# Final output stage: column split of the last output quarter, and when VectorE scales the finished PSUM banks

A Trainium2 kernel in raw Bass, reviewed for correctness before it was run.

## The reference

~~~python
import math
import jax, jax.numpy as jnp
from jax import lax
import numpy as np
D_MODEL = 1024
BATCH = 1
SEQ = 256
DEPTH = 2
N_MIXERS = 2
N_META = 16
RMS_EPS = 1e-6
RET_HEADS = 4
RET_QK_DIM = D_MODEL // RET_HEADS
RET_V_DIM = 2 * D_MODEL // RET_HEADS
RET_CHUNK = 128
ROPE_BASE = 10000.0
LRU_WIDTH = D_MODEL
LRU_BLOCKS = 4
LRU_BLOCK_W = LRU_WIDTH // LRU_BLOCKS
LRU_C = 8.0
LRU_CONV_W = 4
LRU_CONV_LEFT = 2
FFN_HIDDEN = 3 * D_MODEL
FFN_CONV_W = 3
FFN_CONV_LEFT = 1
N_RET = (DEPTH + 1) // 2
N_LRU = DEPTH // 2
kernel_name = "hybrid_retention_rglru_convffn_encoder"
def rmsnorm(x, g):
    xf = x.astype(jnp.float32)
    y = xf * lax.rsqrt(jnp.mean(xf * xf, axis=-1, keepdims=True) + RMS_EPS)
    return (y * g.astype(jnp.float32)).astype(x.dtype)
def dwconv(x, w, b, left):
    K, C = w.shape
    y = lax.conv_general_dilated(
        x, w.astype(x.dtype)[:, None, :], window_strides=(1,),
        padding=[(left, K - 1 - left)], dimension_numbers=("NWC", "WIO", "NWC"),
        feature_group_count=C)
    return y + b.astype(x.dtype)
def rotary(x, pos):
    d = x.shape[-1]
    inv = ROPE_BASE ** (-jnp.arange(0, d, 2, dtype=jnp.float32) / d)
    ang = pos[:, None] * inv[None, :]
    cos = jnp.cos(ang)[None, :, None, :]
    sin = jnp.sin(ang)[None, :, None, :]
    x1, x2 = x[..., : d // 2], x[..., d // 2:]
    return jnp.concatenate([x1 * cos - x2 * sin, x2 * cos + x1 * sin], axis=-1)
def retention_one_direction(q, k, v, log_gamma, include_diag):
    B, H, Tp, dk = q.shape
    dv = v.shape[-1]
    C = RET_CHUNK
    N = Tp // C
    idx = jnp.arange(C, dtype=jnp.float32)
    diff = idx[:, None] - idx[None, :]
    mask = diff >= 0 if include_diag else diff > 0
    lg = log_gamma[:, None, None]
    intra_decay = jnp.where(mask[None], jnp.exp(lg * jnp.maximum(diff, 0.0)[None]), 0.0)
    q_decay = jnp.exp(log_gamma[:, None] * (idx + 1.0)[None])[..., None]
    k_decay = jnp.exp(log_gamma[:, None] * (C - 1.0 - idx)[None])[..., None]
    chunk_decay = jnp.exp(log_gamma * C)[:, None, None]
    def to_chunks(t):
        return t.reshape(B, H, N, C, t.shape[-1]).transpose(2, 0, 1, 3, 4)
    def body(R, inp):
        qc, kc, vc = inp
        s = jnp.einsum("bhid,bhjd->bhij", qc, kc) * intra_decay
        o = jnp.einsum("bhij,bhje->bhie", s, vc) + jnp.einsum("bhid,bhde->bhie", qc, R) * q_decay
        R = chunk_decay * R + jnp.einsum("bhjd,bhje->bhde", kc * k_decay, vc)
        return R, o
    R0 = jnp.zeros((B, H, dk, dv), jnp.float32)
    _, o = lax.scan(body, R0, (to_chunks(q), to_chunks(k), to_chunks(v)))
    return o.transpose(1, 2, 0, 3, 4).reshape(B, H, Tp, dv)
def retention_mixer(h, w_in, w_out, pos):
    B, T, _ = h.shape
    proj = h @ w_in
    q, k, v, g = jnp.split(proj, [D_MODEL, 2 * D_MODEL, 4 * D_MODEL], axis=-1)
    q = rotary(q.astype(jnp.float32).reshape(B, T, RET_HEADS, RET_QK_DIM), pos)
    k = rotary(k.astype(jnp.float32).reshape(B, T, RET_HEADS, RET_QK_DIM), pos) * (RET_QK_DIM ** -0.5)
    v = v.astype(jnp.float32).reshape(B, T, RET_HEADS, RET_V_DIM)
    pad = (-T) % RET_CHUNK
    def prep(t):
        return jnp.pad(t.transpose(0, 2, 1, 3), ((0, 0), (0, 0), (pad, 0), (0, 0)))
    q, k, v = prep(q), prep(k), prep(v)
    log_gamma = jnp.log1p(-jnp.exp2(-5.0 - jnp.arange(RET_HEADS, dtype=jnp.float32)))
    fwd = retention_one_direction(q, k, v, log_gamma, True)
    flip = lambda t: jnp.flip(t, axis=2)
    bwd = flip(retention_one_direction(flip(q), flip(k), flip(v), log_gamma, False))
    o = (fwd + bwd)[:, :, pad:].transpose(0, 2, 1, 3)
    mu = jnp.mean(o, axis=-1, keepdims=True)
    var = jnp.var(o, axis=-1, keepdims=True)
    o = ((o - mu) * lax.rsqrt(var + RMS_EPS)).reshape(B, T, RET_HEADS * RET_V_DIM)
    y = jax.nn.silu(g.astype(jnp.float32)) * o
    return y.astype(h.dtype) @ w_out
def rglru_one_direction(x, w_a, b_a, w_i, b_i, lam, reverse):
    B, T, R = x.shape
    xb = x.reshape(B, T, LRU_BLOCKS, LRU_BLOCK_W)
    ga = jnp.einsum("btnd,nde->btne", xb, w_a.astype(jnp.float32)).reshape(B, T, R) + b_a.astype(jnp.float32)
    gi = jnp.einsum("btnd,nde->btne", xb, w_i.astype(jnp.float32)).reshape(B, T, R) + b_i.astype(jnp.float32)
    r = jax.nn.sigmoid(ga)
    i = jax.nn.sigmoid(gi)
    log_a = -LRU_C * r * jax.nn.softplus(-lam.astype(jnp.float32))
    a = jnp.exp(log_a)
    u = jnp.sqrt(-jnp.expm1(2.0 * log_a)) * (i * x)
    def combine(e1, e2):
        a1, b1 = e1
        a2, b2 = e2
        return a1 * a2, a2 * b1 + b2
    _, hs = lax.associative_scan(combine, (a, u), reverse=reverse, axis=1)
    return hs
def rglru_mixer(h, w_in, conv_w, conv_b, w_a, b_a, w_i, b_i, lam, w_out):
    proj = h @ w_in
    gate, xr = jnp.split(proj, 2, axis=-1)
    xr = dwconv(xr, conv_w, conv_b, LRU_CONV_LEFT).astype(jnp.float32)
    y = (rglru_one_direction(xr, w_a[0], b_a[0], w_i[0], b_i[0], lam[0], False)
         + rglru_one_direction(xr, w_a[1], b_a[1], w_i[1], b_i[1], lam[1], True))
    y = y * jax.nn.gelu(gate.astype(jnp.float32), approximate=True)
    return y.astype(h.dtype) @ w_out
def conv_ffn(h, w_in, conv_w, conv_b, w_out):
    u = dwconv(h @ w_in, conv_w, conv_b, FFN_CONV_LEFT)
    val, gate = jnp.split(u, 2, axis=-1)
    return (jax.nn.gelu(gate, approximate=True) * val) @ w_out
def setup_inputs(seed: int = 0) -> dict:
    key = jax.random.key(seed)
    ks = jax.random.split(key, 20)
    D, R, F, NB, bw = D_MODEL, LRU_WIDTH, FFN_HIDDEN, LRU_BLOCKS, LRU_BLOCK_W
    nrm = jax.random.normal
    a0 = jax.random.uniform(ks[12], (N_LRU, 2, R), jnp.float32, 0.9, 0.999)
    p = a0 ** (1.0 / LRU_C)
    lam = jnp.log(p) - jnp.log1p(-p)
    return {
        "x": nrm(ks[0], (BATCH, SEQ, D), jnp.float32),
        "meta_tokens": nrm(ks[1], (N_META, D), jnp.float32),
        "norm_gains": 1.0 + 0.05 * nrm(ks[2], (DEPTH, 4, D), jnp.float32),
        "ret_w_in": nrm(ks[3], (N_RET, D, 6 * D), jnp.float32) * D ** -0.5,
        "ret_w_out": nrm(ks[4], (N_RET, 2 * D, D), jnp.float32) * (2 * D) ** -0.5,
        "lru_w_in": nrm(ks[5], (N_LRU, D, 2 * R), jnp.float32) * D ** -0.5,
        "lru_conv_w": nrm(ks[6], (N_LRU, LRU_CONV_W, R), jnp.float32) * LRU_CONV_W ** -0.5,
        "lru_conv_b": 0.01 * nrm(ks[7], (N_LRU, R), jnp.float32),
        "lru_w_a": nrm(ks[8], (N_LRU, 2, NB, bw, bw), jnp.float32) * bw ** -0.5,
        "lru_b_a": 0.01 * nrm(ks[9], (N_LRU, 2, R), jnp.float32),
        "lru_w_i": nrm(ks[10], (N_LRU, 2, NB, bw, bw), jnp.float32) * bw ** -0.5,
        "lru_b_i": 0.01 * nrm(ks[11], (N_LRU, 2, R), jnp.float32),
        "lru_lambda": lam,
        "lru_w_out": nrm(ks[13], (N_LRU, R, D), jnp.float32) * R ** -0.5,
        "ffn_w_in": nrm(ks[14], (DEPTH, D, 2 * F), jnp.float32) * D ** -0.5,
        "ffn_conv_w": nrm(ks[15], (DEPTH, FFN_CONV_W, 2 * F), jnp.float32) * FFN_CONV_W ** -0.5,
        "ffn_conv_b": 0.01 * nrm(ks[16], (DEPTH, 2 * F), jnp.float32),
        "ffn_w_out": nrm(ks[17], (DEPTH, F, D), jnp.float32) * F ** -0.5,
    }
def reference(x, meta_tokens, norm_gains, ret_w_in, ret_w_out, lru_w_in, lru_conv_w,
              lru_conv_b, lru_w_a, lru_b_a, lru_w_i, lru_b_i, lru_lambda, lru_w_out,
              ffn_w_in, ffn_conv_w, ffn_conv_b, ffn_w_out):
    B = x.shape[0]
    meta = jnp.broadcast_to(meta_tokens.astype(x.dtype)[None], (B, N_META, D_MODEL))
    h = jnp.concatenate([meta, x], axis=1)
    pos = jnp.arange(h.shape[1], dtype=jnp.float32)
    for i in range(DEPTH):
        g = norm_gains[i]
        j = i // N_MIXERS
        a = rmsnorm(h, g[0])
        if i % N_MIXERS == 0:
            m = retention_mixer(a, ret_w_in[j], ret_w_out[j], pos)
        else:
            m = rglru_mixer(a, lru_w_in[j], lru_conv_w[j], lru_conv_b[j], lru_w_a[j],
                            lru_b_a[j], lru_w_i[j], lru_b_i[j], lru_lambda[j], lru_w_out[j])
        h = h + rmsnorm(m, g[1])
        f = conv_ffn(rmsnorm(h, g[2]), ffn_w_in[i], ffn_conv_w[i], ffn_conv_b[i], ffn_w_out[i])
        h = h + rmsnorm(f, g[3])
    return h[:, N_META:]
_drawn_inputs = setup_inputs
def setup_inputs(seed=0):
    import zlib
    import numpy as np
    out = dict(_drawn_inputs(seed))
    spreads = {}
    factors = {'lru_b_a': 45.412, 'lru_b_i': 27.139, 'ffn_conv_b': 3.056}
    for name, (base, spread) in spreads.items():
        noise = np.random.default_rng([zlib.crc32(name.encode()), seed]).standard_normal(out[name].shape)
        drawn = base * np.exp(spread * noise) if base else spread * noise
        out[name] = __import__('jax').numpy.asarray(drawn.astype(out[name].dtype))
    for name, factor in factors.items():
        out[name] = (out[name] * factor).astype(out[name].dtype)
    return out
~~~

## The kernel before

This version passed the check below.

Parts that the change does not touch are left out, as marked.

~~~python
from contextlib import ExitStack
import concourse.bass as bass
from concourse import mybir
import numpy as np
F32 = mybir.dt.float32
F16 = mybir.dt.float16
ALU = mybir.AluOpType
ACTF = mybir.ActivationFunctionType
AX_X = mybir.AxisListType.X
P = 128
BANK = 512
EPS = 1e-6
W_SCALE = 2.0 ** 6
A_SCALE = 2.0 ** 4
UNSCALE = 1.0 / (W_SCALE * A_SCALE)
D = 1024
SEQ = 256
META = 16
T = SEQ + META
DT = D // P
HEADS = 4
FFN = 3 * D
FT = FFN // P
LRU_TAPS, LRU_LEFT = 4, 2
LRU_BLOCKS = 4
TOK_TILES = [(0, P), (P, P), (2 * P, T - 2 * P)]
NTT = len(TOK_TILES)
HEAD_V = 2 * D // HEADS
DECAY_W = 2 * P + T
KC = 8
CW = 512
SUB = 4
RET_IN = [3 * h for h in range(HEADS)]
RET_OUT = 3 * HEADS
FFN_CHUNKS = 2 * FFN // CW
FFN_OUT_K = FFN // (KC * P)
# ... lines 37 to 43 left out
CHUNKS = FFN1_OUT + 2 * FFN_OUT_K
PE_ORDER = (list(range(FFN0_OUT)) + FFN0_OUT_AT + [XR0, XR1, GT0, GT1, LRU_OUT, LRU_OUT + 1]
            + list(range(FFN1_IN, CHUNKS)))
RANK = {c: n for n, c in enumerate(PE_ORDER)}
RING = [c for c in PE_ORDER if c not in (FFN0_IN + 1, XR0, XR1, GT0, LRU_OUT + 1, FFN1_IN + 1)]
RING_RANK = {c: n for n, c in enumerate(RING)}
def ffn_out(layer, n):
    return FFN1_OUT + n if layer else FFN0_OUT_AT[n]
def used(c, q=SUB - 1):
    return SUB * RANK[c] + q + 1
def before(c):
    return RING[RING_RANK[c] - 2]
JOIN_ORDER = (2, 3, 0, 1, 4, 5, 6, 7)
SPLIT = T - 96
NORM_BASE = (0, DT, 3 * DT, 5 * DT)
PARTS = (slice(0, SPLIT), slice(SPLIT, T))
STAGGERED = (RET_OUT + 3, ffn_out(0, 2 * FFN_OUT_K - 1))
def freed(c, q):
    return used(before(c), SUB - 1 if before(c) in STAGGERED else q)
RET_OUT_ORDER = [(0, 0), (0, 1), (1, 0), (1, 1)]
_order = ([("pre", 0)] + [("head", h) for h in range(HEADS)] + [("post", 0, 0), ("post", 0, 1), ("pre", 1)]
          + [("post", 1, 0), ("post", 1, 1), ("pre", 2), ("post", 2), ("pre", 3)])
ESTIMATE = {which: n + 1 for n, which in enumerate(_order)}
MEAN = {which: n + 1 for n, which in enumerate(w for w in _order if w[0] != "head")}
Y_FFN = [HEADS, HEADS + FFN_CHUNKS + 4]
Y_LRU = HEADS + FFN_CHUNKS
LRU_PARS = 88
TOKEN_LOADS = [(0, 1), (1, 1), (2, 2), (4, 2), (6, 2)]
HALF = KC // 2 * CW
TOKEN_LOAD_OF = [n for n, (_, count) in enumerate(TOKEN_LOADS) for _ in range(count)]
# ... lines 74 to 77 left out
def build(nc, tokens, gains, lru_pars, ffn_pars, chunks, ident, rope, decay, out):
    ctx = ExitStack()
    with ctx:
        def sb(name, shape, dt=F32):
            return ctx.enter_context(nc.sbuf_tensor(name, shape, dt))
        def sem(name):
            return ctx.enter_context(nc.semaphore(name))
# ... lines 85 to 110 left out
        cpar = sb("cpar", [P, 2, FFN_CHUNKS, 16])
        fin_s = sb("fin_s", [P, 8, 2])
        lam = sb("lam", [P, 8, 16])
        spc = sb("spc", [P, 2, 16])
        work = sb("work", [P, 10 * 4 * T])
        work16 = sb("work16", [P, 14 * T + 6 * BANK], F16)
        off = 0
        def carve(*shape):
# ... lines 119 to 140 left out
        qk_lo = work16[:, 4 * T:8 * T].rearrange("p (a b) -> p a b", b=T)
        v_hi = work16[:, 8 * T:8 * T + 3 * BANK].rearrange("p (a b) -> p a b", b=BANK)
        v_lo = work16[:, 8 * T + 3 * BANK:8 * T + 6 * BANK].rearrange("p (a b) -> p a b", b=BANK)
        s_hi = work16[:, 8 * T + 6 * BANK:11 * T + 6 * BANK].rearrange("p (a b) -> p a b", b=T)
        s_lo = work16[:, 11 * T + 6 * BANK:14 * T + 6 * BANK].rearrange("p (a b) -> p a b", b=T)
        v_hi4, v_lo4 = [v.rearrange("p n (e m) -> p n e m", m=P) for v in (v_hi, v_lo)]
        def halves(v, x):
            return v.rearrange("p (g x) t -> p x g t", x=2)[:, x]
        R_HI, R_LO = 32, 64
# ... lines 150 to 163 left out
        y_hi_flat, y_lo_flat = [v.rearrange("p a b -> p (a b)") for v in (y_hi, y_lo)]
        y_hi_f32, y_lo_f32 = [v.bitcast(F32) for v in (y_hi_flat, y_lo_flat)]
        g0_place, g1_place = work[:, 0:2 * n_parts], work[:, 2 * n_parts:4 * n_parts]
        mT_flat = mT.rearrange("p a b -> p (a b)")
        tail16 = work[:, 4 * n_parts:5 * n_parts].bitcast(F16)
        l_place = work16[:, 2 * DT * T:3 * DT * T].bitcast(F32)
        lr = [quad(mT_flat, 0), quad(y_lo_f32, 2), quad(y_lo_f32, 1), quad(g0_place, 2)]
        li = [quad(mT_flat, 1), quad(y_hi_f32, 2), quad(y_hi_f32, 1), quad(l_place, 0)]
        la = [quad(g0_place, 0), quad(g0_place, 1), quad(decay_all, 1), quad(g1_place, 0)]
        x_raw = [sq[:, 4 * k:4 * k + 4, :] for k in range(2)]
        a_late = {2: quad(y_lo_f32, 2), 3: quad(y_hi_f32, 2)}
        regions = [work16[:, k * DT * T:(k + 1) * DT * T] for k in range(2)]
        xc_hi = [v[:, 0:4 * T].rearrange("p (a b) -> p a b", b=T) for v in regions]
        xc_lo = [v[:, 4 * T:8 * T].rearrange("p (a b) -> p a b", b=T) for v in regions]
        ggel = [v.bitcast(F32).rearrange("p (a b) -> p a b", b=T) for v in regions]
        third = (w_hi_third[:], decay_all.bitcast(F16)[:, 0:KC * CW])
        elsewhere = {GW0: (gw_hi[0], gw_lo[0]), GW1: (gw_hi[1], gw_lo[1]), XR0: (tail16, work16[:, 0:KC * CW]),
                     FFN0_IN + 1: third, XR1: third, FFN1_IN + 1: third,
                     GT0: (y_hi_flat[:, 0:KC * CW], y_lo_flat[:, 0:KC * CW]), LRU_OUT + 1: third}
        g_row = mT.rearrange("p a b -> p (a b)")[:, 0:D]
        fin = sq.rearrange("p a b -> p (a b)")[:, 0:2 * D].rearrange("p (a b) -> p a b", b=D)
        fin_sq = work[:, 0:BANK]
        off = 6 * 4 * T
        h_blocks = carve(DT, SEQ)
        h_rows = carve(2, D)
        assert off <= 10 * 4 * T
        ps = ctx.enter_context(nc.psum_tensor("ps", [P, 8, BANK], F32))
        X, Y = 0, 4
        GATE_SET = [X, Y, X, Y, Y, X, Y, X]
        STAT = X
        STAT_IN = [X + 3, X + 3, Y + 3, Y + 3]
        HEAD_BANKS = [(X, Y), (Y, X), (X, Y), (Y, X)]
        FULL = [X, Y]
        PART_BANK = [(Y, X), (X, Y)]
        FFN_BANKS = [(Y, X), (X, Y)]
        def part_mean(i, part, cols):
            return ps[:, PART_BANK[i][part], BANK // 2 + cols.start - PARTS[part].start:BANK // 2 + cols.stop - PARTS[part].start]
        def part_out(i, part, n):
            return ps[:, PART_BANK[i][part] + n, 0:PARTS[part].stop - PARTS[part].start]
        LAST = X + 2
        def gain(norm, dt):
            return gains_sb[:, norm * DT + dt:norm * DT + dt + 1]
        LC, LB, LBA, LBI, LL = 0, 32, 40, 56, 72
        def lpar(base, i):
            return par[:, base + i:base + i + 1]
        def tap_col(layer, j, tap, n):
            return cpar[:, layer, j, tap * 4 + n:tap * 4 + n + 1]
        x_landed = [sem(f"x_landed{j}") for j in range(len(TOKEN_LOADS))]
        first_landed = [sem(f"first_landed{j}") for j in range(3)]
        first_high = sem("first_high")
        first_low = sem("first_low")
        sq_pair = sem("sq_pair")
        ones_set = sem("ones_set")
        par_landed = sem("par_landed")
        table_landed = sem("table_landed")
        w_landed = [[sem(f"w_landed{s}_{j}") for j in range(2)] for s in range(2)]
        whi_made = sem("whi_made")
        wlo_made = sem("wlo_made")
        w_used = sem("w_used")
        bank_up = sem("bank_up")
        gain_ready = sem("gain_ready")
        par_raw = sem("par_raw")
        par_ready = sem("par_ready")
        lam_abs = sem("lam_abs")
        lam_exp = sem("lam_exp")
        eps_set = sem("eps_set")
        warm_set = sem("warm_set")
        ident_landed = sem("ident_landed")
        m_sq = sem("m_sq")
        m_scaled = sem("m_scaled")
        m_sq_b = sem("m_sq_b")
        m_part = sem("m_part")
        part_up = sem("part_up")
        part_added = sem("part_added")
        v_made = sem("v_made")
        h_new = sem("h_new")
        h_sq = sem("h_sq")
        sum_h = sem("sum_h")
        sum_m = sem("sum_m")
        ms_up = sem("ms_up")
        rs_est = sem("rs_est")
# ... lines 245 to 323 left out
        def _(sp):
# ... lines 325 to 371 left out
            load_ffn_in(FFN1_IN)
            for c in range(FFN1_OUT, CHUNKS):
                load(c)
            sp.wait_ge(h_new, 3 * DT)
            sp.dma_start(g_row, gains[1, 3, :].partition_broadcast(P)).then_inc(g_row_landed, 16)
            sp.wait_ge(blocks_made, 2)
            for f in range(4):
                for r in range(4):
                    for tt in range(2):
                        to = h_rows[r * 32:(r + 1) * 32, tt, :].rearrange("p (d g j) -> p d g j", g=4, j=32)
                        t0 = tt * P + r * 32
                        sp.dma_start(to[:, :, f, :], h_blocks[f * 32:(f + 1) * 32, :, t0:t0 + 32]).then_inc(rows_landed, 16)
            for b in range(4):
                sp.wait_ge(fin_out, b + 1)
                tt, half = b // 2, b % 2
                sp.dma_start(out[0, tt * P:(tt + 1) * P, half * BANK:(half + 1) * BANK],
                             fin[:, tt, half * BANK:(half + 1) * BANK]).then_inc(stored, 16)
            sp.wait_ge(stored, 64)
        @block.scalar
        def _(act):
            def prep(c, q, i=0):
# ... lines 393 to 398 left out
                elif c == GT0:
                    act.wait_ge(w_used, used(ffn_out(0, 2 * FFN_OUT_K - 2)))
                elif c == XR1:
                    act.wait_ge(w_used, used(FFN0_IN + 1))
                elif c == FFN1_IN + 1:
                    act.wait_ge(w_used, used(LRU_OUT + 1))
                elif c == LRU_OUT + 1:
                    act.wait_ge(w_used, used(XR1))
                elif c >= 2 and c not in elsewhere:
                    act.wait_ge(w_used, freed(c, q) + 2 * SUB * i)
                act.activation(part(0, c, q), flat(stage, c, q), ACTF.Copy, scale=W_SCALE).then_inc(whi_made, 1)
            def estimate(bank, t0, up, n_up, n):
                act.wait_ge(up, n_up)
                if n > 1:
                    act.wait_ge(rs_made, n - 1)
                act.activation(rs0[:, t0:T], ps[:, bank, t0:T], ACTF.Abs_reciprocal_sqrt,
                               bias=eps_sb[:, 0:1]).then_inc(rs_est, 1)
            def load_estimate_table():
# ... lines 417 to 448 left out
            def out_square(c, i, half, n, t0, q=SUB - 1):
                if c == LRU_OUT + 1 and n < 3:
                    act.wait_ge(bank_up, 3 * half + n + 1)
                elif n == 0 or half == 1 or c == LRU_OUT + 1:
                    act.wait_ge(w_used, used(c, n if c in STAGGERED else q))
                bank = FULL[i] if i < 2 else (X, Y)[half]
                act.activation(sq[:, half * 4 + n, t0:T], ps[:, bank + n, t0:T], ACTF.Square,
                               scale=UNSCALE).then_inc(m_sq, 1)
            def out_squares(c, i, half, t0, q=SUB - 1):
                for n in range(4):
                    out_square(c, i, half, n, t0, q)
            def part_square(c, i, part, n):
                if part == 0:
                    act.wait_ge(part_up, 4 * i + n + 1)
                else:
                    act.wait_ge(w_used, used(c, n))
                act.activation(sq[:, 4 + n, PARTS[part]], part_out(i, part, n), ACTF.Square,
                               scale=UNSCALE).then_inc(m_sq_b if part else m_sq, 1)
# ... lines 467 to 517 left out
            def head_squares(h):
                bank = HEAD_BANKS[h][0]
                act.wait_ge(o_up, h + 1)
                for n in range(4):
                    last = act.activation(osq[:, n, :], ps[:, bank + n, 0:T], ACTF.Square, scale=1.0 / A_SCALE ** 2)
                last.then_inc(o_sq, 1)
            for h in range(HEADS):
# ... lines 525 to 644 left out
            def gates(n):
                blk, d, s = n // 2, n % 2, GATE_SET[n]
                act.wait_ge(gates_up, n + 1)
                for to, base, first in ((lr, LBA, s), (li, LBI, s + 2)):
                    for m in range(2):
                        last = act.activation(to[blk][:, d, m, :], ps[:, first + m, 0:T], ACTF.Tanh,
                                              scale=UNSCALE / 2, bias=lpar(base, d * DT + 2 * blk + m))
                last.then_inc(r_out, 1)
            def pairs_of(blk):
# ... lines 654 to 731 left out
            out_squares(LRU_OUT + 1, 2, 0, T0_LRU_OUT, 1)
            out_scaled(0)
            out_square(LRU_OUT + 1, 2, 1, 0, T0_LRU_OUT)
            out_scaled(1)
            for n in range(1, 4):
                out_square(LRU_OUT + 1, 2, 1, n, T0_LRU_OUT)
            estimate(STAT, T0_LRU_OUT, ms_up, MEAN[("post", 2)], ESTIMATE[("post", 2)])
            norm_input(3, T0_LRU_OUT, (4, 6))
            prep(FFN1_IN + 1, 2)
            prep(FFN1_IN + 1, 3)
            estimate_input(3, T0_LRU_OUT)
            prep(FFN1_IN + 2, 0)
            prep(FFN1_IN + 2, 1)
            def fin_square(bank, cols, total, n_before):
                if n_before:
                    act.wait_ge(fin_sum, n_before)
                act.activation(fin_sq[:, cols], ps[:, bank, cols], ACTF.Square, scale=UNSCALE,
                               accum_out=total).then_inc(fin_sum, 1)
            def fin_estimate(tt, total, base, n_sum, n_base):
                act.wait_ge(fin_sum, n_sum)
                act.wait_ge(fin_base, n_base)
                act.activation(fin_s[:, 3, tt:tt + 1], total, ACTF.Abs_reciprocal_sqrt, scale=1.0 / D,
                               bias=base).then_inc(fin_est, 1)
            ffn_in(1, FFN1_IN)
            for n in range(2 * FFN_OUT_K):
                c = FFN1_OUT + n
                if c + 2 < CHUNKS:
                    for q in range(SUB):
                        if (n, q) not in ((0, 0), (0, 1)):
                            prep(c + 2, q)
                if n == 2 * FFN_OUT_K - 2:
                    load_estimate_table()
                if n == FFN_OUT_K:
                    for tt in range(2):
                        act.wait_ge(w_used, used(FFN1_OUT + FFN_OUT_K - 1))
                        fin_square(X + tt, slice(0, BANK), fin_s[:, 0, tt:tt + 1], tt)
            act.wait_ge(w_used, used(CHUNKS - 1, 0))
            fin_square(Y, slice(0, BANK), fin_s[:, 1, 0:1], 2)
            fin_estimate(0, fin_s[:, 1, 0:1], fin_s[:, 6, 0:1], 3, 1)
            act.wait_ge(w_used, used(CHUNKS - 1, 1))
            fin_square(Y + 1, slice(0, BANK // 2), fin_s[:, 1, 1:2], 3)
            act.wait_ge(w_used, used(CHUNKS - 1))
            fin_square(LAST, slice(BANK // 2, BANK), fin_s[:, 2, 1:2], 4)
            fin_estimate(1, fin_s[:, 2, 1:2], fin_s[:, 7, 1:2], 5, 2)
        @block.vector
        def _(dve):
            step = [0]
            def mark(ins):
                step[0] += 1
                ins.then_inc(dve_step, 1)
                return step[0]
            def after(n):
                dve.wait_ge(dve_step, n)
            def link(ins):
                after(mark(ins))
            def prep(c, q, i=0):
                dve.wait_ge(whi_made, SUB * c + q + 1 + 2 * SUB * i)
                if c in (GW0, GW1):
                    dve.wait_ge(fylo_made, FFN_CHUNKS)
                elif c >= 2 and c not in elsewhere:
                    dve.wait_ge(w_used, freed(c, q) + 2 * SUB * i)
                dve.scalar_tensor_tensor(out=part(1, c, q), in0=flat(stage, c, q), scalar=W_SCALE, in1=part(0, c, q),
                                         op0=ALU.mult, op1=ALU.subtract).then_inc(wlo_made, 1)
            def rsqrt(to, bank, t0, n):
                dve.wait_ge(rs_est, n)
                link(dve.tensor_tensor(rs1[:, t0:T], rs0[:, t0:T], rs0[:, t0:T], ALU.mult))
                link(dve.scalar_tensor_tensor(out=rs1[:, t0:T], in0=ps[:, bank, t0:T], scalar=EPS,
                                              in1=rs1[:, t0:T], op0=ALU.add, op1=ALU.mult))
                dve.scalar_tensor_tensor(out=to[:, t0:T], in0=rs1[:, t0:T], scalar=3.0, in1=rs0[:, t0:T],
                                         op0=ALU.subtract, op1=ALU.mult).then_inc(rs_made, 1)
                dve.wait_ge(rs_made, n)
            def rsqrt_input(i, t0):
                rsqrt(rs_in, STAT_IN[i], t0, ESTIMATE[("pre", i)])
            def norm_low(i, n, dt, t0):
                dve.wait_ge(ahi_made, NORM_BASE[i] + n + 1)
                dve.scalar_tensor_tensor(out=a_lo[:, dt, t0:T], in0=hT[:, dt, t0:T], scalar=gain(2 * i, dt),
                                         in1=a_hi[:, dt, t0:T], op0=ALU.mult,
                                         op1=ALU.subtract).then_inc(alo_made, 1)
            def out_scale(i, t0):
                for dt in range(4):
                    dve.wait_ge(m_sq, i * DT + dt + 1)
                    last = dve.tensor_scalar(mT[:, dt, t0:T], ps[:, FULL[i] + dt, t0:T], gain(2 * i + 1, dt), None,
                                             ALU.mult)
# ... lines 815 to 924 left out
            def v_evict(h):
                bank = HEAD_BANKS[h][0] if h else Y
                dve.wait_ge(w_used, used(RET_IN[h]))
                dve.transpose(v_blocks, ps[:, bank:bank + 4, 0:2 * P])
                dve.transpose(v_edge, ps[:, bank:bank + 4, T - 32:T]).then_inc(v_out, 1)
            def head_gated(h):
                bank = HEAD_BANKS[h][0]
                dve.wait_ge(g_silu, h + 1)
                dve.wait_ge(o_sq, h + 1)
                if h:
                    dve.wait_ge(ylo_made, h)
                dve.scalar_tensor_tensor(out=oT, in0=ps[:, bank:bank + 4, 0:T], scalar=-0.5 / A_SCALE, in1=gT,
                                         op0=ALU.mult, op1=ALU.mult).then_inc(o_gated, 1)
            def head_y(h):
# ... lines 939 to 979 left out
            for h in range(HEADS):
                c = RET_IN[h]
                A, G = HEAD_BANKS[h]
# ... lines 983 to 1007 left out
                rot = rotq.rearrange("p (g x) t -> p x g t", x=2)
                dve.wait_ge(w_used, used(c + 1))
                for x, op in ((0, ALU.subtract), (1, ALU.add)):
                    mark(dve.tensor_tensor(rot[:, x], qk[:, x], cos, ALU.mult))
# ... lines 1012 to 1028 left out
                if h:
                    v_halves()
                dve.wait_ge(w_used, used(c + 2))
                times_rs(gT, G).then_inc(g_out, 1)
                dve.wait_ge(s_up, h + 1)
# ... lines 1034 to 1083 left out
            def ffn_chunk(layer, first_in, j):
# ... lines 1085 to 1087 left out
                n0 = layer * FFN_CHUNKS + j
                dve.wait_ge(w_used, used(c))
                times_rs(u_in[b], s, t0).then_inc(u_out, 1)
                if (layer, j) != (0, 0):
# ... lines 1092 to 1129 left out
            def x_evict(k):
                dve.wait_ge(w_used, used((XR0, XR1)[k]))
                times_rs(x_raw[k], (X, Y)[k]).then_inc(x_out, 1)
            def x_tap(k, pair, tap):
# ... lines 1134 to 1191 left out
            def gate_evict(k):
                dve.wait_ge(w_used, used((GT0, GT1)[k]))
                times_rs(ggel[k], (X, Y)[k], T0_LRU_OUT).then_inc(gt_out, 1)
            def lru_y(blk, both):
# ... lines 1196 to 1233 left out
            lru_y(0, both[0])
            lru_y(1, both[1])
            gated[2] = gated_x(2)
            prep(LRU_OUT + 1, 0)
            gated[3] = gated_x(3)
            lru_q(2)
            lru_v(2, gated[2])
            lru_y_low(0)
            lru_y_low(1)
            gate_evict(1)
            lru_q(3)
            lru_v(3, gated[3])
            both[2] = lru_scan(2, lru_drive(2))
            lru_y(2, both[2])
            driven = lru_drive(3)
            lru_y_low(2)
            both[3] = lru_scan(3, driven)
            lru_y(3, both[3])
            prep(LRU_OUT + 1, 1)
            lru_y_low(3)
            prep(LRU_OUT + 1, 2)
            prep(LRU_OUT + 1, 3)
            prep(LRU_OUT + 2, 0)
            prep(LRU_OUT + 2, 1)
            dve.wait_ge(m_sq, 2 * DT + 4)
            link(dve.tensor_tensor(sq[:, 0:2, T0_LRU_OUT:T], sq[:, 0:2, T0_LRU_OUT:T], sq[:, 2:4, T0_LRU_OUT:T],
                                   ALU.add))
            dve.tensor_tensor(sq[:, 0, T0_LRU_OUT:T], sq[:, 0, T0_LRU_OUT:T], sq[:, 1, T0_LRU_OUT:T],
                              ALU.add).then_inc(sum_m, 1)
            prep(LRU_OUT + 2, 2)
            prep(LRU_OUT + 2, 3)
            residual(2, T0_LRU_OUT)
            prep(FFN1_IN + 1, 2)
            prep(FFN1_IN + 1, 3)
            rsqrt_input(3, T0_LRU_OUT)
            ffn_in(1, FFN1_IN)
            def fin_scale(bank, at, cols):
                dve.scalar_tensor_tensor(out=fin[:, at, cols], in0=ps[:, bank, cols.start % BANK:(cols.stop - 1) % BANK + 1],
                                         scalar=-UNSCALE / 2, in1=g_row[:, cols], op0=ALU.mult,
                                         op1=ALU.mult).then_inc(fin_m, 1)
            def final(tt, total, base, bank, cols, n_sum):
                ms, r0, t_, r = [fin_s[:, n, tt:tt + 1] for n in (4, 3, 5, 4)]
                dve.wait_ge(fin_sum, n_sum)
                link(dve.tensor_scalar(ms, total, 1.0 / D, base, ALU.mult, ALU.add))
                fin_scale(bank, tt, cols)
                dve.wait_ge(fin_est, tt + 1)
                link(dve.tensor_scalar(t_, ms, r0, r0, ALU.mult, ALU.mult))
                link(dve.scalar_tensor_tensor(out=r, in0=t_, scalar=3.0, in1=r0, op0=ALU.subtract, op1=ALU.mult))
                dve.wait_ge(fin_m, n_sum)
                for half in range(2):
                    cols = slice(half * BANK, (half + 1) * BANK)
                    dve.scalar_tensor_tensor(out=fin[:, tt, cols], in0=fin[:, tt, cols], scalar=r,
                                             in1=h_rows[:, tt, cols], op0=ALU.mult,
                                             op1=ALU.add).then_inc(fin_out, 1)
            def transposed(half):
                four = slice(4 * half, 4 * half + 4)
                dve.transpose(h_blocks[:, four, :], hT[:, four, META:T]).then_inc(blocks_made, 1)
            for n in range(2 * FFN_OUT_K):
                c = FFN1_OUT + n
                if c + 2 < CHUNKS:
                    for q in range(SUB):
                        prep(c + 2, q)
                if n < 2:
                    transposed(n)
                if n == FFN_OUT_K:
                    dve.wait_ge(g_row_landed, 16)
                    for tt in range(2):
                        dve.wait_ge(fin_sum, tt + 1)
                        fin_scale(X + tt, tt, slice(0, BANK))
                    dve.tensor_scalar(fin_s[:, 6, :], fin_s[:, 0, :], 1.0 / D, EPS, ALU.mult,
                                      ALU.add).then_inc(fin_base, 1)
            dve.wait_ge(fin_base, 1)
            dve.wait_ge(rows_landed, 32 * 16)
            final(0, fin_s[:, 1, 0:1], fin_s[:, 6, 0:1], Y, slice(BANK, 2 * BANK), 3)
            dve.wait_ge(fin_sum, 4)
            dve.tensor_scalar(fin_s[:, 7, 1:2], fin_s[:, 1, 1:2], 1.0 / D, fin_s[:, 6, 1:2], ALU.mult,
                              ALU.add).then_inc(fin_base, 1)
            fin_scale(Y + 1, 1, slice(BANK, BANK + BANK // 2))
            dve.wait_ge(fin_base, 2)
            final(1, fin_s[:, 2, 1:2], fin_s[:, 7, 1:2], LAST, slice(BANK + BANK // 2, 2 * BANK), 5)
        @block.gpsimd
        def _(pool):
            step = [0]
            def link(ins):
                step[0] += 1
                ins.then_inc(pool_step, 1)
                pool.wait_ge(pool_step, step[0])
            def sum_parts(i):
                pool.wait_ge(m_sq, i * DT + 2)
                ins = pool.tensor_tensor(sq_sum[:], sq[:, 0, :], sq[:, 1, :], ALU.add)
                for dt in (2, 3):
                    link(ins)
                    pool.wait_ge(m_sq, i * DT + dt + 1)
                    ins = pool.tensor_tensor(sq_sum[:], sq_sum[:], sq[:, dt, :], ALU.add)
                ins.then_inc(sum_m, 1)
                pool.wait_ge(sum_m, 2 * i + 1)
                cols = PARTS[1]
                for n in range(3):
                    if n:
                        link(ins)
                    pool.wait_ge(m_sq_b, 4 * i + n + 1)
                    ins = pool.tensor_tensor(sq_sum[:, cols], sq_sum[:, cols], sq[:, 4 + n, cols], ALU.add)
                ins.then_inc(sum_m, 1)
            for n, size in enumerate((D, HEAD_V)):
                pool.memset(ones_sb[:, n, :], 1.0 / size).then_inc(ones_set, 1)
            pool.memset(v_hi[:, 2, :], 0.0).then_inc(zeroed, 1)
            pool.memset(s_hi[:, 2, :], 0.0).then_inc(zeroed, 1)
            for h in range(HEADS - 1):
                pool.wait_ge(o_sq, h + 1)
                link(pool.tensor_tensor(osq[:, 0:2, :], osq[:, 0:2, :], osq[:, 2:4, :], ALU.add))
                pool.tensor_tensor(osq[:, 0, :], osq[:, 0, :], osq[:, 1, :], ALU.add).then_inc(sum_o, 1)
            pool.wait_ge(ms_up, MEAN[("pre", 0)])
            sum_parts(0)
            pool.wait_ge(ms_up, MEAN[("pre", 1)])
            sum_parts(1)
        @block.tensor
        def _(pe):
            def three(o, w_h, w_l, x_h, x_l, start, stop):
                pe.matmul(o, w_h, x_h, start=start, stop=False)
                pe.matmul(o, w_h, x_l, start=False, stop=False)
# ... lines 1354 to 1444 left out
            def normed_parts(c, i, k_mean):
                wh, wl = weights(c)
                bank = PART_BANK[i - 1][0]
                for part, cols in enumerate(PARTS):
                    for pair in range(KC // 2):
# ... lines 1450 to 1453 left out
                        for k in (2 * pair, 2 * pair + 1):
                            pe.wait_ge(ahi_made, NORM_BASE[i] + DT * part + k + 1)
                            for n in range(4):
                                col = slice(n * P, (n + 1) * P)
                                pe.matmul(ps[:, bank + n, cols], wh[:, k, col], a_hi[:, k, cols], start=k == 0,
                                          stop=False)
                                pe.matmul(ps[:, bank + n, cols], wl[:, k, col], a_hi[:, k, cols], start=False,
                                          stop=False)
                        pe.wait_ge(alo_made, NORM_BASE[i] + DT * part + 2 * pair + 2)
                        for k in (2 * pair, 2 * pair + 1):
                            for n in range(4):
                                mm = pe.matmul(ps[:, bank + n, cols], wh[:, k, n * P:(n + 1) * P], a_lo[:, k, cols],
                                               start=False, stop=k == KC - 1)
                        if part:
# ... lines 1468 to 1534 left out
            for _ in range(20):
                pe.matmul(ps[:, X, 0:T], y_lo[:, 0, 0:P], y_lo[:, 0, :], start=True, stop=True)
            def head_norm(h, bank):
                pe.wait_ge(sum_o, h + 1)
                if h == HEADS - 1:
                    pe.wait_ge(o_gated, HEADS)
                pe.matmul(ps[:, bank, 0:T], ones_sb[:, 1, :], osq[:, 0, :], start=True,
                          stop=True).then_inc(gn_up, 1)
            def heads(k):
# ... lines 1544 to 1551 left out
            for h in range(HEADS):
                c = RET_IN[h]
                A, G = HEAD_BANKS[h]
# ... lines 1555 to 1688 left out
            pe.wait_ge(whi_made, SUB * (LRU_OUT + 1) + 3)
            late_products(wh, y_hi, 2, 1)
            pe.wait_ge(ylo_made, HEADS + 3)
            late_products(wh, y_lo, 2, 0)
            late_products(wh, y_lo, 2, 1)
            pe.wait_ge(yhi_made, Y_LRU + 4)
            late_products(wh, y_hi, 3, 0)
            pe.wait_ge(whi_made, SUB * (LRU_OUT + 1) + 4)
            late_products(wh, y_hi, 3, 1)
            pe.wait_ge(wlo_made, SUB * (LRU_OUT + 1) + 2)
            late_products(wl, y_hi, 3, 0)
            pe.wait_ge(ylo_made, HEADS + 4)
            for m in range(4):
                mm = late_product(wh, y_lo, 3, 0, m, True)
                if m < 3:
                    mm.then_inc(bank_up, 1)
            mm.then_inc(w_used, 2)
            for m in range(4):
                late_product(wh, y_lo, 3, 1, m)
                if m == 0:
                    pe.wait_ge(wlo_made, SUB * (LRU_OUT + 1) + 3)
                late_product(wl, y_hi, 2, 1, m)
                if m == 0:
                    pe.wait_ge(wlo_made, SUB * (LRU_OUT + 1) + 4)
                mm = late_product(wl, y_hi, 3, 1, m, True)
                if m < 3:
                    mm.then_inc(bank_up, 1)
            mm.then_inc(w_used, 2)
            for dt in (4, 5, 0, 6, 7):
                if dt == 0:
                    pe.wait_ge(sum_m, 5)
                mean_part(2, T0_LRU_OUT, dt, start=dt == 4)
            keep_clock(0)
            ffn_in(1, FFN1_IN, 3)
            pe.wait_ge(u_out, 2 * FFN_CHUNKS - 1)
            def tokens(tt, half, k, wh, wl, parts=(0, 1)):
                tok = slice(META + tt * P, META + (tt + 1) * P)
                yh, yl = y_hi[:, k, tok], y_lo[:, k, tok]
                places = [((X, Y)[half] + tt, slice(0, BANK))]
                if (tt, half) == (1, 1):
                    places = [((Y + 1, LAST)[n], slice(n * BANK // 2, (n + 1) * BANK // 2)) for n in parts]
                for bank, cols in places:
                    o = ps[:, bank, cols]
                    pe.matmul(o, yh, wh[:, cols], start=k == 0, stop=False)
                    pe.matmul(o, yh, wl[:, cols], start=False, stop=False)
                    mm = pe.matmul(o, yl, wh[:, cols], start=False, stop=k == FT - 1)
                return mm
            for n in range(2 * FFN_OUT_K - 1):
                c, (half, kg) = FFN1_OUT + n, divmod(n, FFN_OUT_K)
                for k in range(KC):
                    if k % 2 == 0:
                        pe.wait_ge(wlo_made, SUB * c + k // 2 + 1)
                    if half == 0:
                        gated(1)(kg * KC + k)
                    wh, wl = [v[:, k, :] for v in weights(c)]
                    for tt in range(2):
                        mm = tokens(tt, half, kg * KC + k, wh, wl)
                    if k % 2 == 1:
                        mm.then_inc(w_used, 1)
                if n == 0:
                    pe.wait_ge(u_out, 2 * FFN_CHUNKS)
            wh, wl = weights(CHUNKS - 1)
            pe.wait_ge(wlo_made, SUB * CHUNKS)
            for tt, parts in ((0, ()), (1, (0,)), (1, (1,))):
                for k in range(KC):
                    mm = tokens(tt, 1, (FFN_OUT_K - 1) * KC + k, wh[:, k, :], wl[:, k, :], parts)
                mm.then_inc(w_used, 2 if parts == (1,) else 1)
def columns(v):
    return v.reshape(-1, P).T
def weight_chunks(inputs):
    def rows(w, k0=0):
        return w.reshape(-1, P, w.shape[1])[k0:k0 + KC].transpose(1, 0, 2)
    def plain(w, k0, n0):
        return rows(w, k0)[:, :, n0:n0 + CW]
    def pair(w, n0, n1):
        return np.concatenate([rows(w)[:, :, n:n + CW // 2] for n in (n0, n1)], 2)
    def gates(block0):
        w = np.stack([inputs["lru_w_a"][0], inputs["lru_w_i"][0]], 1)[:, :, block0:block0 + 2]
        return w.reshape(2, 2, 2, 2, P, 2 * P).transpose(4, 2, 0, 1, 3, 5)
    wi, wo, lru_in = inputs["ret_w_in"][0], inputs["ret_w_out"][0], inputs["lru_w_in"][0]
    of = {}
# ... lines 1770 to 1784 left out
    of[LRU_OUT + 1] = quarter_rows[1].transpose(2, 3, 0, 1, 4)
    halves = np.stack([of[c].reshape(P, 2, HALF) for c in range(CHUNKS)]).transpose(0, 2, 1, 3).reshape(CHUNKS, -1)
    first = of[0].reshape(P, KC, CW)
    halves[0] = np.concatenate([first[:, k:k + n].ravel() for k, n in TOKEN_LOADS])
    return halves.reshape(2 * CHUNKS * P, HALF)
def laid_out(inputs):
    tokens = np.concatenate([inputs["meta_tokens"], inputs["x"][0]]).reshape(T, DT, P).transpose(2, 1, 0)
# ... lines 1792 to 1809 left out
def kernel(**inputs):
# ... lines 1811 to 1816 left out
    for name, a in named.items():
        arrays[f"in_{name}"] = a
        args.append(nc.dram_tensor(f"in_{name}", a.shape, mybir.dt.from_np(a.dtype), kind="ExternalInput").ap())
    args.append(nc.dram_tensor("out", (1, SEQ, D), F32, kind="ExternalOutput").ap())
# ... lines 1821 to 1824 left out
~~~

## The change

The change shortens the tail after the last matmul. The last quarter of the output is split 384/128 instead of 256/256, so that only 128 columns remain to be squared and scaled once TensorE has finished. For each last-half bank, VectorE now multiplies the finished bank by the gain row behind a wait on TensorE's `w_used`, instead of first waiting for ScalarE's sum of squares of that bank. The scaling then overlaps the squaring, and the small per-token statistics wait on `fin_sum`.

~~~diff
--- before.py
+++ after.py
@@ -200,8 +200,9 @@
             return ps[:, PART_BANK[i][part], BANK // 2 + cols.start - PARTS[part].start:BANK // 2 + cols.stop - PARTS[part].start]
         def part_out(i, part, n):
             return ps[:, PART_BANK[i][part] + n, 0:PARTS[part].stop - PARTS[part].start]
         LAST = X + 2
+        LAST_PARTS = (slice(0, 3 * BANK // 4), slice(3 * BANK // 4, BANK))
         def gain(norm, dt):
             return gains_sb[:, norm * DT + dt:norm * DT + dt + 1]
         LC, LB, LBA, LBI, LL = 0, 32, 40, 56, 72
         def lpar(base, i):
@@ -768,11 +769,11 @@
             act.wait_ge(w_used, used(CHUNKS - 1, 0))
             fin_square(Y, slice(0, BANK), fin_s[:, 1, 0:1], 2)
             fin_estimate(0, fin_s[:, 1, 0:1], fin_s[:, 6, 0:1], 3, 1)
             act.wait_ge(w_used, used(CHUNKS - 1, 1))
-            fin_square(Y + 1, slice(0, BANK // 2), fin_s[:, 1, 1:2], 3)
+            fin_square(Y + 1, LAST_PARTS[0], fin_s[:, 1, 1:2], 3)
             act.wait_ge(w_used, used(CHUNKS - 1))
-            fin_square(LAST, slice(BANK // 2, BANK), fin_s[:, 2, 1:2], 4)
+            fin_square(LAST, LAST_PARTS[1], fin_s[:, 2, 1:2], 4)
             fin_estimate(1, fin_s[:, 2, 1:2], fin_s[:, 7, 1:2], 5, 2)
         @block.vector
         def _(dve):
             step = [0]
@@ -1270,13 +1271,14 @@
             def fin_scale(bank, at, cols):
                 dve.scalar_tensor_tensor(out=fin[:, at, cols], in0=ps[:, bank, cols.start % BANK:(cols.stop - 1) % BANK + 1],
                                          scalar=-UNSCALE / 2, in1=g_row[:, cols], op0=ALU.mult,
                                          op1=ALU.mult).then_inc(fin_m, 1)
-            def final(tt, total, base, bank, cols, n_sum):
+            def final(tt, total, base, q, bank, cols, n_sum):
                 ms, r0, t_, r = [fin_s[:, n, tt:tt + 1] for n in (4, 3, 5, 4)]
+                dve.wait_ge(w_used, used(CHUNKS - 1, q))
+                fin_scale(bank, tt, cols)
                 dve.wait_ge(fin_sum, n_sum)
                 link(dve.tensor_scalar(ms, total, 1.0 / D, base, ALU.mult, ALU.add))
-                fin_scale(bank, tt, cols)
                 dve.wait_ge(fin_est, tt + 1)
                 link(dve.tensor_scalar(t_, ms, r0, r0, ALU.mult, ALU.mult))
                 link(dve.scalar_tensor_tensor(out=r, in0=t_, scalar=3.0, in1=r0, op0=ALU.subtract, op1=ALU.mult))
                 dve.wait_ge(fin_m, n_sum)
@@ -1303,15 +1305,17 @@
                     dve.tensor_scalar(fin_s[:, 6, :], fin_s[:, 0, :], 1.0 / D, EPS, ALU.mult,
                                       ALU.add).then_inc(fin_base, 1)
             dve.wait_ge(fin_base, 1)
             dve.wait_ge(rows_landed, 32 * 16)
-            final(0, fin_s[:, 1, 0:1], fin_s[:, 6, 0:1], Y, slice(BANK, 2 * BANK), 3)
+            final(0, fin_s[:, 1, 0:1], fin_s[:, 6, 0:1], 0, Y, slice(BANK, 2 * BANK), 3)
+            dve.wait_ge(w_used, used(CHUNKS - 1, 1))
+            fin_scale(Y + 1, 1, slice(BANK + LAST_PARTS[0].start, BANK + LAST_PARTS[0].stop))
             dve.wait_ge(fin_sum, 4)
             dve.tensor_scalar(fin_s[:, 7, 1:2], fin_s[:, 1, 1:2], 1.0 / D, fin_s[:, 6, 1:2], ALU.mult,
                               ALU.add).then_inc(fin_base, 1)
-            fin_scale(Y + 1, 1, slice(BANK, BANK + BANK // 2))
             dve.wait_ge(fin_base, 2)
-            final(1, fin_s[:, 2, 1:2], fin_s[:, 7, 1:2], LAST, slice(BANK + BANK // 2, 2 * BANK), 5)
+            final(1, fin_s[:, 2, 1:2], fin_s[:, 7, 1:2], SUB - 1, LAST,
+                  slice(BANK + LAST_PARTS[1].start, BANK + LAST_PARTS[1].stop), 5)
         @block.gpsimd
         def _(pool):
             step = [0]
             def link(ins):
@@ -1725,9 +1729,9 @@
                 tok = slice(META + tt * P, META + (tt + 1) * P)
                 yh, yl = y_hi[:, k, tok], y_lo[:, k, tok]
                 places = [((X, Y)[half] + tt, slice(0, BANK))]
                 if (tt, half) == (1, 1):
-                    places = [((Y + 1, LAST)[n], slice(n * BANK // 2, (n + 1) * BANK // 2)) for n in parts]
+                    places = [((Y + 1, LAST)[n], LAST_PARTS[n]) for n in parts]
                 for bank, cols in places:
                     o = ps[:, bank, cols]
                     pe.matmul(o, yh, wh[:, cols], start=k == 0, stop=False)
                     pe.matmul(o, yh, wl[:, cols], start=False, stop=False)
~~~

## The check

The check is the build for the chip, then a run in the instruction-level simulator with its race detector on. The run must end, and the outputs must be finite and agree with the reference within bounds. The ways it can end:

A. it passes
B. a data race: two accesses to the same memory (SBUF, PSUM or DRAM) that nothing orders, a PSUM bank conflict among them
C. a semaphore race: a wait that different increments can meet, or an increment or clear that is not ordered with a wait and can change what the wait sees
D. deadlock or hang: instructions wait on each other for ever, whether the build finds the cycle, the simulator stops, or the run times out
E. NaN or inf turns up in an output or on the way
F. wrong values: finite, but they differ from the reference by more than the check allows
G. a read of memory that was never written or still holds another tile's data, or an access out of bounds
H. the build refuses the kernel: no space, an operand or instruction that the hardware rules do not allow, or a check of the builder such as low-precision accumulation
I. the chip stops the program with an error

## The review, before the run

**PSUM banks Y, Y+1 and LAST (highest risk).** TensorE writes each bank. ScalarE then reads it in `fin_square`, and VectorE reads it in `fin_scale`.

Before the change, VectorE ran `dve.wait_ge(fin_sum, n_sum)` first. `fin_sum` is incremented by the very ScalarE instruction that reads the bank, so the two reads were in sequence.

After the change, both engines start from the same event:
- Bank Y: ScalarE waits `used(CHUNKS - 1, 0)` and squares columns 0:512. VectorE waits the same value through `q = 0` and scales columns 0:512.
- Bank Y+1: both wait `used(CHUNKS - 1, 1)` and read columns 0:384.
- Bank LAST: both wait `used(CHUNKS - 1)` (q = 3) and read columns 384:512.

No semaphore orders the ScalarE read against the VectorE read in any of the three pairs. VectorE's `fin_sum` waits of 3, 4 and 5 now come after the corresponding `fin_scale`. On bank Y, ScalarE has already passed `fin_sum` 2 long before, so both engines can begin together. Each streams 512 columns on all 128 partitions, so overlap is expected rather than marginal.

Neither side writes PSUM, so the values cannot be changed by a plain read-write hazard. The PSUM page of the Trainium skill, however, says that two different engines in one bank and quadrant collide even when both only read. The chip does not arbitrate, and the readers can get wrong data.

The rest of the kernel follows that rule:
- `head_gated` waits `o_sq` before reading the bank that ScalarE squares.
- `out_scale` waits `m_sq` bank by bank.
- `rsqrt` waits `rs_est` before reading the statistic bank.
- The first-half `fin_scale(X + tt, ...)` still sits behind `dve.wait_ge(fin_sum, tt + 1)`.

The three changed calls are the only visible places that drop this order. The remaining doubt is whether the detector counts a read-read pair as a bank conflict.

**TensorE against the readers.** The last chunk finishes Y, then Y+1, then LAST, with increments 1, 1 and 2. These meet `q` = 0, 1 and 3. While Y is read TensorE is in Y+1 or LAST, so no write meets a read in one bank. Safe.

**Columns.** `LAST_PARTS` is 0:384 and 384:512. TensorE, ScalarE and VectorE all use it. `cols.start % BANK:(cols.stop - 1) % BANK + 1` maps 512:896 to 0:384 and 896:1024 to 384:512. The parts cover the half with no gap, and every column read was written. One accumulation group lives in each bank. Safe.

**Counts.** `fin_m` reaches 2 from the first half, 3 at Y, 4 at Y+1 and 5 at LAST. `final` waits 3 and 5. `fin_sum` reaches 1 to 5 in a chain on ScalarE. `fin_base` reaches 1, then 2 after `fin_sum` 4, and ScalarE's second estimate waits for that 2. No cycle.

**`fin` (aliases `sq`).** `fin_scale` now writes columns 512:1024 of each row earlier. VectorE had already waited `fin_sum` 1 and 2 at `n == FFN_OUT_K`, which places it after ScalarE's earlier use of `sq`. The `w_used` wait covers TensorE's earlier reads. The stores of `fin[:, 0]` do not touch `fin[:, 1]`. Safe.

**`fin_s` and `fin_sq`.** The totals are still read only after their `fin_sum` wait. `fin_sq` belongs to ScalarE alone, and its reuse is chained by `n_before`. Safe.

**`g_row`, `h_rows`.** `g_row_landed` and `rows_landed` are both waited on before the moved calls. Safe.

**Numerics.** The sum of squares is split 512 + 384 + 128 instead of 512 + 256 + 256, and the formula is unchanged.

**Least trusted place:** `fin_scale(bank, tt, cols)` in `final`, and the loose `fin_scale(Y + 1, ...)`, both now ahead of their `fin_sum` wait.

A 26%, B 66%, C 2%, D 1%, E 1%, F 2%, G 1%, H 0.5%, I 0.5%.

Forecast: B.

## The result

The version failed with a data race.

~~~text
PsumBankConflict: PSUM bank conflict (core 0): Activation READ(ps) and the earlier DVE READ(ps) both use PSUM bank 4, partitions 0-31, and nothing orders them: the earlier instruction is DVE instruction #815 and engine Activation is only synchronized with DVE instructions through #811. Two engines may not access one 2048-byte PSUM bank within the same 32-partition quadrant at the same time, reads included and whether or not their bytes overlap (here partitions 0-127 on DVE and 0-127 on Activation): the bank is one single-ported RAM per partition and the hardware does not arbitrate. On trn2 the NEFF runs to completion and NRT reports TRAINIUM_NC_ERROR_TYPE_PSUM_COLLISION (NRT_EXEC_COMPLETED_WITH_ERR, code 1004), a colliding read can return corrupted data and a colliding Activation or DVE write is mostly dropped; measured for every pairing of a PE write, an Activation read or write and a DVE read or write in one block, clean across quadrants and across banks. Order the two with a semaphore wait, or put them on different banks. (neuron-cc's scheduler fences such pairs, in a pass concourse does not run; Tile serializes the accesses to each PSUM bank.)
Prior Instruction I-3760 : DVE TensorScalarPtr wait:S[w_used]>=229 out=[dt.float32@sq_set+512:[[2176, 128], [1, 512]]] in=[dt.float32@ps_set+2048:[[4096, 128], [1, 512]], -0.00048828125, dt.float32@mT_set+512:[[2176, 128], [1, 512]]] op0=AluOpType.mult reverse0=False op1=AluOpType.mult reverse1=False apply_transpose=False is_tensor_scalar_addr=False is_scalar_tensor_tensor=True is_tensor_tensor_scan=False negate_second_output=False  update:S[fin_m]++1
Current Instruction I-1984 : ACT Activation wait:S[fin_sum]>=2 out=[dt.float32@work_set:[[10880, 128], [1, 512]], dt.float32@fin_s_set+2:[[16, 128], [1, 1]]] in=[dt.float32@ps_set+2048:[[4096, 128], [1, 512]], 0, 0.0009765625, 0] func=ActivationFunctionType.Square  update:S[fin_sum]++1
~~~

## The repair

A later version passed the same check. Against the failing version:

~~~diff
--- before.py
+++ after.py
@@ -1266,24 +1266,23 @@
             residual(2, T0_LRU_OUT)
             prep(FFN1_IN + 1, 2)
             prep(FFN1_IN + 1, 3)
             rsqrt_input(3, T0_LRU_OUT)
             ffn_in(1, FFN1_IN)
             def fin_scale(bank, at, cols):
                 dve.scalar_tensor_tensor(out=fin[:, at, cols], in0=ps[:, bank, cols.start % BANK:(cols.stop - 1) % BANK + 1],
                                          scalar=-UNSCALE / 2, in1=g_row[:, cols], op0=ALU.mult,
                                          op1=ALU.mult).then_inc(fin_m, 1)
-            def final(tt, total, base, q, bank, cols, n_sum):
+            def final(tt, total, base, bank, cols, n_sum):
                 ms, r0, t_, r = [fin_s[:, n, tt:tt + 1] for n in (4, 3, 5, 4)]
-                dve.wait_ge(w_used, used(CHUNKS - 1, q))
-                fin_scale(bank, tt, cols)
                 dve.wait_ge(fin_sum, n_sum)
                 link(dve.tensor_scalar(ms, total, 1.0 / D, base, ALU.mult, ALU.add))
+                fin_scale(bank, tt, cols)
                 dve.wait_ge(fin_est, tt + 1)
                 link(dve.tensor_scalar(t_, ms, r0, r0, ALU.mult, ALU.mult))
                 link(dve.scalar_tensor_tensor(out=r, in0=t_, scalar=3.0, in1=r0, op0=ALU.subtract, op1=ALU.mult))
                 dve.wait_ge(fin_m, n_sum)
                 for half in range(2):
                     cols = slice(half * BANK, (half + 1) * BANK)
                     dve.scalar_tensor_tensor(out=fin[:, tt, cols], in0=fin[:, tt, cols], scalar=r,
                                              in1=h_rows[:, tt, cols], op0=ALU.mult,
                                              op1=ALU.add).then_inc(fin_out, 1)
@@ -1300,26 +1299,25 @@
                 if n == FFN_OUT_K:
                     dve.wait_ge(g_row_landed, 16)
                     for tt in range(2):
                         dve.wait_ge(fin_sum, tt + 1)
                         fin_scale(X + tt, tt, slice(0, BANK))
                     dve.tensor_scalar(fin_s[:, 6, :], fin_s[:, 0, :], 1.0 / D, EPS, ALU.mult,
                                       ALU.add).then_inc(fin_base, 1)
             dve.wait_ge(fin_base, 1)
             dve.wait_ge(rows_landed, 32 * 16)
-            final(0, fin_s[:, 1, 0:1], fin_s[:, 6, 0:1], 0, Y, slice(BANK, 2 * BANK), 3)
-            dve.wait_ge(w_used, used(CHUNKS - 1, 1))
-            fin_scale(Y + 1, 1, slice(BANK + LAST_PARTS[0].start, BANK + LAST_PARTS[0].stop))
+            final(0, fin_s[:, 1, 0:1], fin_s[:, 6, 0:1], Y, slice(BANK, 2 * BANK), 3)
             dve.wait_ge(fin_sum, 4)
             dve.tensor_scalar(fin_s[:, 7, 1:2], fin_s[:, 1, 1:2], 1.0 / D, fin_s[:, 6, 1:2], ALU.mult,
                               ALU.add).then_inc(fin_base, 1)
+            fin_scale(Y + 1, 1, slice(BANK + LAST_PARTS[0].start, BANK + LAST_PARTS[0].stop))
             dve.wait_ge(fin_base, 2)
-            final(1, fin_s[:, 2, 1:2], fin_s[:, 7, 1:2], SUB - 1, LAST,
+            final(1, fin_s[:, 2, 1:2], fin_s[:, 7, 1:2], LAST,
                   slice(BANK + LAST_PARTS[1].start, BANK + LAST_PARTS[1].stop), 5)
         @block.gpsimd
         def _(pool):
             step = [0]
             def link(ins):
                 step[0] += 1
                 ins.then_inc(pool_step, 1)
                 pool.wait_ge(pool_step, step[0])
             def sum_parts(i):
~~~

## Why

**The fault.** The change moves VectorE's read of each last-half PSUM bank ahead of the wait that ordered it after ScalarE's read of the same bank. In `final`, the new order is:

- `dve.wait_ge(w_used, used(CHUNKS - 1, q))`
- `fin_scale(bank, tt, cols)`
- `dve.wait_ge(fin_sum, n_sum)`

**The two instructions in the message.** The DVE instruction waits `w_used` >= 229. It reads `ps` from element 2048 = 4 × 512, which is bank 4, or `Y`, over 512 columns. It writes at offset 512 of `sq`, which is `fin[:, 0, 512:1024]`. That is the `fin_scale` inside `final(0, ..., 0, Y, ...)`. The value 229 is `used(CHUNKS - 1, 0)`, which is 4 × 57 + 1.

The Activation instruction reads the same 512 columns of bank 4. It writes its total at offset 2 of `fin_s`, which is `fin_s[:, 1, 0:1]`, and it waits `fin_sum` >= 2. That is `fin_square(Y, slice(0, BANK), fin_s[:, 1, 0:1], 2)`, placed just after `act.wait_ge(w_used, used(CHUNKS - 1, 0))`.

**Why nothing orders them.** Both instructions start from the same TensorE increment. ScalarE's `fin_sum` >= 2 is a wait on its own earlier squares. VectorE waits for `fin_sum` 3 only after its read. ScalarE first waits for `fin_base` in `fin_estimate`, which comes after the square, and that increment precedes VectorE's read of `Y` anyway.

The "through #811" also fits. If only compute instructions are numbered, four instructions come after #811, up to and including #815. They are the two `fin_scale` calls on X and X+1, the `fin_base` `tensor_scalar`, and the `fin_scale` on `Y`. #811 would then be the last `prep`, which reaches ScalarE through `wlo_made`, TensorE and `w_used`. This numbering is an inference.

**The other two pairs.** The message names bank `Y` only, and no other finding is printed. By the code, `Y + 1` and `LAST` have the same gap. VectorE's reads come before its `fin_sum` waits for 4 and 5, while ScalarE's squares of those banks supply those counts. Those two conflicts were not run separately.

**What repairs it.** All three reads go back behind the matching wait:

- In `final`, `fin_scale(bank, tt, cols)` again follows `dve.wait_ge(fin_sum, n_sum)`. This covers `Y` with 3 and `LAST` with 5.
- The loose `fin_scale(Y + 1, ...)` again follows `dve.wait_ge(fin_sum, 4)`.

`fin_sum` is incremented on completion of the ScalarE instruction that reads the bank, so the two reads can no longer overlap. This is a cure and not a silencing. It gives up the intended overlap of squaring and scaling.

**Lines that do not matter.** Removing `q` and the `w_used` waits is tidying. ScalarE waits for the same `w_used` value before its square, so `fin_sum` already implies it. The position of `fin_scale` before or after the `tensor_scalar` on `ms` or `base` does not matter to this conflict either, as long as it follows the `fin_sum` wait (not run). `LAST_PARTS` stays in the passing version, so the 384/128 split was not at fault.

**Not settled.** The evidence gives no timing. It does not show how long the two reads would overlap, or whether the uneven split alone shortens the tail.

## On a chip

Yes, where the two reads overlap in time: the Trainium skill's PSUM page reports that a ScalarE read and a VectorE read of one bank and quadrant raised a collision on every measured run, with status 1004 and mostly wrong data for the readers. Here that could corrupt both the sum of squares and the scaled output. This kernel's own overlap on a chip was not run.

## The review in hindsight

The review named the failing pair and the right letter. The deciding step was to ask what the old `fin_sum` wait had ordered besides the data dependency: "`fin_sum` is incremented by the very ScalarE instruction that reads the bank, so the two reads were in sequence." It then set the new `w_used` values side by side for each bank and found the same starting event on both engines.

One flaw is real. It kept 26% on a pass because of "whether the detector counts a read-read pair as a bank conflict", although the PSUM page it cited includes reads against reads, and its own list showed the kernel serializing exactly such pairs at `head_gated` and `out_scale` (the `rs_est` wait in `rsqrt` is also needed for the data in `rs0`). Those lines were grounds for more confidence. The remark that overlap is "expected rather than marginal" was not backed by any timing, and the conflict does not need it.

## What to carry to other kernels

When a wait is moved or replaced to gain overlap, list everything the old wait ordered, including accesses that share no data dependency. In PSUM, two reads by different engines in the same bank and 32-partition quadrant need an order just as a write and a read do. If both engines wait on the same producer's increment, that wait orders them after the producer but not against each other. Accesses that are meant to overlap have to be in different banks or quadrants; check every other order they need as well.
